# A change to a kernel

A Trainium2 kernel in Tile. Each change is traced through the code before it is run; then its result is given, and at the end why.

## The inputs

From the reference program:

~~~python
D_MODEL = 1024
BATCH = 1
SEQ = 512
DEPTH = 2
N_A = DEPTH // 2
N_B = DEPTH - N_A
HEAD_DIM = 64
MEM_LEN = 256
N_MEM_HEADS = 4
MEM_WIDTH = N_MEM_HEADS * HEAD_DIM
MIX_WIDTH = D_MODEL - MEM_WIDTH
CONV_CH = MIX_WIDTH
CONV_WIDTH = 31
N_FOX_HEADS = MIX_WIDTH // HEAD_DIM
D_FF = 2816
FFN_CONV_WIDTH = 3
BLOCK_Q = 128
RMS_EPS = 1e-6
LN_EPS = 1e-5
GRID_W = 64
CHUNK = 128
Q_BLOCK = 128
D_A = D_MODEL // 2
H_A = 8
HD_A = D_A // H_A
D_B = D_MODEL // 2
H_B = D_B // HEAD_DIM
KV_HEADS = 2
Q_PER_KV = H_B // KV_HEADS
D_KV = KV_HEADS * HEAD_DIM
ROPE_AXIS_DIM = HEAD_DIM // 2
ROPE_THETA = 10000.0
EPS = 1e-6
SPLITS = (D_A, D_A, D_A, D_B, D_KV, D_KV, D_B)
D_IN = sum(SPLITS)
D_MIX = D_A + D_B
_drawn_inputs = setup_inputs
def setup_inputs(seed=0):
    out = dict(first_inputs(seed))
    for name, value in second_inputs(seed + 1).items():
        if name != "x":
            out[name + "_2"] = value
    return out
def setup_inputs(seed=0):
    import zlib
    import numpy as np
    out = dict(_drawn_inputs(seed))
    spreads = {}
    factors = {'ln_b': 2.724, 'g_mem': 6.029, 'ln_a_b_2': 3.948, 'q_norm_g_2': 8.0, 'k_norm_g_2': 8.0}
    for name, (base, spread) in spreads.items():
        noise = np.random.default_rng([zlib.crc32(name.encode()), seed]).standard_normal(out[name].shape)
        drawn = base * np.exp(spread * noise) if base else spread * noise
        out[name] = __import__('jax').numpy.asarray(drawn.astype(out[name].dtype))
    for name, factor in factors.items():
        out[name] = (out[name] * factor).astype(out[name].dtype)
    return out
~~~

## The kernel

This version passes the check below. Parts that the changes do not touch are left out, as marked.

~~~python
from collections import deque
from contextlib import ExitStack
import concourse.bass as bass
import concourse.tile as tile
from concourse import mybir
from concourse._compat import with_exitstack
F32 = mybir.dt.float32
F32R = mybir.dt.float32r
I32 = mybir.dt.int32
AF = mybir.ActivationFunctionType
ALU = mybir.AluOpType
AX = mybir.AxisListType
ENG = mybir.EngineType
S = 512
D = 1024
KD = 8
MEM = 256
DFF = 2816
NP = DFF // 128
CH = 768
TAPS = 31
STEPS = 6
TAP0 = 4 * STEPS
NT = TAPS - TAP0
VW = S + 32
VAW = 256 + 12
RMS_EPS = 1e-6
LN_EPS = 1e-5
GROUPS = [list(range(0, 6)), list(range(6, 12)), list(range(12, 17)), list(range(17, 22))]
def ffn_steps():
    steps, todo = [], []
    for g, pairs in enumerate(GROUPS):
        for n, i in enumerate(pairs):
            steps.append(("pair", i))
            if n >= 1:
                steps += todo[:3]
                todo = todo[3:]
        steps += todo
        todo = [("down", g, m) for m in range(8)]
    return steps + todo
def weight_plan():
    plan = []
    def add(*names, cols=1024):
        plan.extend((n, cols) for n in names)
    for i in range(3):
        add(f"ga.{i}", f"gg.{i}")
# ... lines 47 to 51 left out
    for l in range(2):
# ... lines 53 to 61 left out
        for st in ffn_steps():
            if st[0] == "pair":
                add(f"ug{l}.{st[1]}", f"uv{l}.{st[1]}")
            else:
                add(f"dn{l}.{st[1]}.{st[2]}", cols=128 * len(GROUPS[st[1]]))
    for l in range(2):
        add(f"bk{l}")
        add(*[f"bq{l}.{t}" for t in range(4)])
        add(*[f"bw{l}.{c}" for c in range(4)])
        add(f"bv{l}", f"bh{l}.0", f"bh{l}.1", f"bh{l}.2", f"ws{l}", f"bh{l}.3")
        add(*[f"bu{l}.{t}" for t in range(4)])
        add(*[f"bg{l}.{t}" for t in range(4)])
        add(*[f"bo{l}.{m}" for m in range(8)])
    offs, at = {}, 0
    for name, cols in plan:
        offs[name] = (at, cols)
        at += 128 * cols
    return plan, offs, at
PLAN, OFFS, WTOTAL = weight_plan()
ORDER = [n for n, _ in PLAN]
PCOLS = [
    ("g_mix", 16), ("b_glu", 12), ("w_dw_a", 6 * NT), ("b_dw_a", 6), ("ln_g", 6), ("ln_b", 6),
    ("g_kv", 8), ("b_f", 1), ("fq", 3), ("fk", 3), ("g_mem", 8), ("g_ffn", 16), ("w_dw_f", 2 * 44 * 3), ("b_dw_f", 88),
    ("g_final", 8), ("pre_g", 16), ("post_g", 16), ("qn", 2), ("kn", 2), ("onehot", 12), ("sel", 2),
    ("lng2", 8), ("lnb2", 8),
]
POFF, _at = {}, 0
for _n, _w in PCOLS:
    POFF[_n] = (_at, _w)
    _at += _w
PTOTAL = _at
OPB = 34
YB = 16
FOXS = (3,)
WRAW = 3
WLO = 3
WHI = 4
THB = 4
GF = 2
WARM = 16
VB = 3
SUBS = 4
@with_exitstack
def two_blocks_kernel(ctx: ExitStack, tc: tile.TileContext, xT, memT, wflat, params, ident_d, mask_d,
                      rope, sbrow, pgrow, out):
    nc = tc.nc
    V, A, G, T = nc.vector, nc.scalar, nc.gpsimd, nc.tensor
    gp = ctx.enter_context(tc.tile_pool(name="gp", bufs=1))
    pp = ctx.enter_context(tc.tile_pool(name="pp", bufs=1, space=bass.MemoryType.PSUM))
    def op(dt=F32R, n="op"):
        return gp.tile([128, 512], dt, tag="op", name=n, bufs=OPB)
    def ps(tag, bufs):
        return pp.tile([128, 512], F32, tag=tag, name=tag, bufs=bufs)
    def ps_mm():
        return ps("mm", 4)
    def ps_s():
        return ps("s", 2)
    def ps_t():
        return ps("t", 2)
    def small(shape, n, bufs=4):
        return gp.tile(shape, F32, tag=n, name=n, bufs=bufs)
    prm = gp.tile([128, PTOTAL], F32, name="prm")
    gmix = gp.tile([128, 16], F32, name="gmix")
    ident = gp.tile([128, 128], F32, name="ident")
    identr = gp.tile([128, 128], F32R, name="identr")
    maskr = gp.tile([128, 128], F32R, name="maskr")
    mraw = op(F32, "mraw")[:, :128]
    ones = gp.tile([128, 128], F32, name="ones")
    onesr = gp.tile([128, 128], F32R, name="onesr")
    gfp = gp.tile([128, 8], F32, name="gfp")
    qg8 = gp.tile([128, 2], F32, name="qg8")
    x = [gp.tile([128, S], F32, name=f"x{k}") for k in range(KD)]
    def P(name, i=0, w=1):
        if name == "g_mix":
            return gmix[:, i:i + w]
        o = POFF[name][0] + i
        return prm[:, o:o + w]
    def tt(o, a, b, f):
        V.tensor_tensor(out=o, in0=a, in1=b, op=f)
    def stt(o, a, s, b, f0, f1):
        V.scalar_tensor_tensor(out=o, in0=a, scalar=s, in1=b, op0=f0, op1=f1)
    def ts(o, a, s1, f0, s2=None, f1=None):
        if f1 is None:
            V.tensor_scalar(out=o, in0=a, scalar1=s1, scalar2=None, op0=f0)
        else:
            V.tensor_scalar(out=o, in0=a, scalar1=s1, scalar2=s2, op0=f0, op1=f1)
    def act(o, a, f, **k):
        A.activation(out=o, in_=a, func=f, **k)
    def f32(ap):
        return ap.bitcast(F32)
    def mm(o, l, r, start, stop):
        T.matmul(out=o, lhsT=l, rhs=r, start=start, stop=stop)
    def mm3(o, lh, ll, rh, rl, start, stop):
        mm(o, lh, rh, start, False)
        mm(o, lh, rl, False, False)
        mm(o, ll, rh, False, stop)
# ... lines 158 to 160 left out
    def later(n, fn):
        delayed.append((clock[0] + n, fn))
    def tick():
        clock[0] += 1
        while delayed and min(d[0] for d in delayed) <= clock[0]:
            i = min(range(len(delayed)), key=lambda j: delayed[j][0])
            delayed.pop(i)[1]()
        if back:
            back.popleft()()
    def flush():
        while delayed:
            i = min(range(len(delayed)), key=lambda j: delayed[j][0])
            delayed.pop(i)[1]()
    def drain():
        while back or delayed:
            tick()
    def run(gen, n=None):
        for _ in gen:
            tick()
            if n is not None:
                n -= 1
                if n == 0:
                    return False
        return True
    def chain(gens):
        for g in gens:
            yield from g
    def split(src, hi, lo, n=0):
        A.copy(hi, src)
        if n:
            later(n, lambda: tt(lo, src, f32(hi), ALU.subtract))
        else:
            tt(lo, src, f32(hi), ALU.subtract)
    def split_scaled(src, s, hi, lo, n=0):
        act(hi, src, AF.Copy, scale=s)
        if n:
            later(n, lambda: stt(lo, src, s, f32(hi), ALU.mult, ALU.subtract))
        else:
            stt(lo, src, s, f32(hi), ALU.mult, ALU.subtract)
    wat = {"dma": 0, "split": 0}
    raws, parts = {}, {}
    def wdma_to(i):
        while wat["dma"] <= min(i, len(ORDER) - 1):
            n = wat["dma"]
            off, c = OFFS[ORDER[n]]
            raws[n] = gp.tile([128, 1024], F32, tag="wraw", name="wraw", bufs=WRAW)
            nc.sync.dma_start(out=raws[n][:, :c], in_=wflat[off:off + 128 * c].rearrange("(p c) -> p c", p=128))
            wat["dma"] += 1
    def wsplit_to(i):
        while wat["split"] <= min(i, len(ORDER) - 1):
            n = wat["split"]
            wdma_to(n)
            if ORDER[n][:2] in ("cd", "ws"):
                return
            c = OFFS[ORDER[n]][1]
            raw = raws.pop(n)
            hi = gp.tile([128, 1024], F32R, tag="whi", name="whi", bufs=WHI)
            lo = gp.tile([128, 1024], F32R, tag="wlo", name="wlo", bufs=WLO)
            split(raw[:, :c], hi[:, :c], lo[:, :c])
            parts[n] = hi, lo
            wat["split"] += 1
            wdma_to(n + 2)
    def raw_weights(name):
        i = ORDER.index(name)
        assert wat["split"] == i
        wdma_to(i + 2)
        wat["split"] += 1
        return raws.pop(i)
    def weights(name):
        i = ORDER.index(name)
        wsplit_to(i)
        return i, parts.pop(i)
    def mt(name, ops, evac, ks=None, ahead=2):
        i, (hi, lo) = weights(name)
        o = ps_mm()
        n = len(ops)
        w = ops[0][0].shape[-1]
        for e, k in enumerate(ks or range(n)):
            c = slice(k * 128, (k + 1) * 128)
            mm3(o[:, :w], hi[:, c], lo[:, c], ops[k][0], ops[k][1], e == 0, e == n - 1)
            if e == 1:
                wsplit_to(i + ahead)
            yield
        evac(o)
    def mts(names, ops, evacs):
        ws = []
        for n in names:
            i, w = weights(n)
            ws.append(w)
        os = [ps_mm() for _ in names]
        for k in range(KD):
            c = slice(k * 128, (k + 1) * 128)
            for (hi, lo), o in zip(ws, os):
                mm3(o, hi[:, c], lo[:, c], ops[k][0], ops[k][1], k == 0, k == KD - 1)
            yield
        wsplit_to(i + 2)
        for e, o in zip(evacs, os):
            e(o)
    def token_major(names, ops, width, per, evac, ahead=2):
        nb = ops[0][0].shape[-1] // 128
        os = [ps_mm() for _ in range(nb)]
# ... lines 262 to 273 left out
        for t in range(nb):
            evac(t, os[t])
    def token_blocks(names, ops, width, per, evac):
        ws = []
        for n in names:
# ... lines 279 to 292 left out
    def colsum(srcs, rhs, w=1):
        nb = srcs[0].shape[-1] // 128
        o = ps_t()
        ov = o[:, :nb * len(srcs) * w].rearrange("p (b s w) -> p b s w", b=nb, w=w)
        for s, src in enumerate(srcs):
            for b in range(nb):
                mm(ov[:, b, s, :], src[:, b * 128:(b + 1) * 128], rhs, True, True)
        return ov
    def rsqrt(o, v):
        n = v.shape[-1]
        i = gp.tile([128, 40], I32, tag="rsi", name="rsi", bufs=1)[:, :n]
        t = gp.tile([128, 40], F32, tag="rst", name="rst", bufs=1)[:, :n]
        ts(i, v.bitcast(I32), 1, ALU.logical_shift_right)
        ts(o.bitcast(I32), i, -1.0, ALU.mult, float(0x5F3759DF), ALU.add)
        for _ in range(3):
            tt(t, o, o, ALU.mult)
            stt(t, t, -0.5, v, ALU.mult, ALU.mult)
            stt(o, t, 1.5, o, ALU.add, ALU.mult)
    def spread_a(r, w=128):
        nb = r.shape[1]
        R = gp.tile([128, 4, 128], F32, tag="spread", name="spread", bufs=1)
        V.tensor_copy(R[:, :nb, :].rearrange("p b (g w) -> p b g w", w=w),
                      r.unsqueeze(3).to_broadcast([128, nb, 128 // w, w]))
        return R, nb
    def spread_b(Rn, dst):
        R, nb = Rn
        o = ps_t()
        for b in range(nb):
            T.transpose(out=o[:, b * 128:(b + 1) * 128], in_=R[:, b, :], identity=ident)
        A.copy(dst, o[:, :nb * 128])
    def rb_tile():
        return gp.tile([128, S], F32, tag="rb", name="rb", bufs=1)
    class Sq:
        def __init__(self, n=S, tag="ss"):
            self.ss = gp.tile([128, n], F32, tag=tag, name=tag, bufs=1)
            self.n = n
            self.first = True
        def add(self, src, n=0, **k):
            if self.first:
                act(self.ss, src, AF.Square, **k)
                self.first = False
                return
            q = gp.tile([128, S], F32, tag="sq", name="sq", bufs=2)[:, :self.n]
            act(q, src, AF.Square, **k)
            if n:
                later(n, lambda: tt(self.ss, self.ss, q, ALU.add))
            else:
                tt(self.ss, self.ss, q, ALU.add)
    class Norm:
        def __init__(self, sq, d=D, eps=RMS_EPS):
            self.sq, self.d, self.eps = sq, d, eps
        def a(self):
            c = colsum([self.sq.ss], ones[:, 0:1])[:, :, 0, 0]
            n = c.shape[-1]
            v = small([128, 4], "var")
            self.r = small([128, 4], "rs4")
            ts(v[:, :n], c, 1.0 / self.d, ALU.mult, self.eps, ALU.add)
            rsqrt(self.r[:, :n], v[:, :n])
            self.R = spread_a(self.r[:, :n].unsqueeze(2))
        def b(self, dst=None):
            self.rb = rb_tile() if dst is None else dst
            spread_b(self.R, self.rb)
    def feed(k, gname, gi, sq=None, h=None, n=0):
        h = h or (op(), op())
        split_scaled(x[k], P(gname, gi + k), h[0], h[1], n)
        if sq is not None:
            sq.add(x[k], n)
        return h
    def residual(hs, sq, gname, gi):
        def done(m, o):
            tt(x[m], x[m], o, ALU.add)
            hs.append(feed(m, gname, gi, sq, None, 1))
        return done
    HALVES = ((slice(0, 64), slice(64, 128)), (slice(64, 128), slice(0, 64)))
    def stack_hi(src, tiles, dup):
        for hh, (r, o) in enumerate(HALVES):
            t = tiles[2 * hh] if dup else tiles[hh]
            A.copy(t[r], src[r])
            if dup:
                A.copy(t[o], src[r])
    def stack_lo(src, tiles, dup):
        for hh, (r, o) in enumerate(HALVES):
            if dup:
                h, l = tiles[2 * hh], tiles[2 * hh + 1]
                tt(l[r], src[r], f32(h[r]), ALU.subtract)
                A.copy(l[o], f32(l[r]))
            else:
                t = tiles[hh]
                tt(t[o], src[r], f32(t[r]), ALU.subtract)
    class Pair:
        def __init__(self, wp, nks, value, mask, sink):
            self.wp, self.nks, self.value, self.mask, self.sink = wp, nks, value, mask, sink
            self.nj = nks[-1] // 128
            self.scale = None
        def begin(self):
            self.sums = small([128, 8], "sums", 3)
            self.p = [[None] * 4 for _ in range(2)]
            self.t, self.turned = [None] * 2, [None] * 2
        def scores(self, hh, i):
            nk = self.nks[i]
            self.s = ps_s()
            q = slice(i * 128, (i + 1) * 128)
            terms = self.terms[hh]
            for a, (st, mv) in enumerate(terms):
                mm(self.s[:, :nk], st[:, q], mv[:, :nk], a == 0, a == len(terms) - 1 and not self.mask)
            if self.mask:
                mm(self.s[:, nk - 128:nk], identr, maskr, False, True)
        def maxima(self, hh, i):
            self.nm = small([128, 1], "nmx")
            V.reduce_max(out=self.nm, in_=self.s[:, :self.nks[i]], axis=AX.X, negate=True)
            if self.scale:
                tt(self.nm, self.nm, self.scale(hh, i), ALU.mult)
        def exps(self, hh, i):
            nk = self.nks[i]
            p = self.wp.tile([128, nk], F32, tag=f"p{i}", name=f"p{i}", bufs=3)
            self.p[hh][i] = p
            c = 4 * hh + i
            act(p, self.s[:, :nk], AF.Exp, bias=self.nm, scale=self.scale(hh, i) if self.scale else 1.0,
                accum_out=self.sums[:, c:c + 1])
        def first(self, j):
            return next(i for i, nk in enumerate(self.nks) if nk > j * 128)
        def turn(self, hh, j):
            i0 = self.first(j)
            self.t[hh] = ps_t()
            for i in range(i0, 4):
                T.transpose(out=self.t[hh][:, (i - i0) * 128:(i - i0 + 1) * 128],
                            in_=self.p[hh][i][:, j * 128:(j + 1) * 128], identity=ident)
        def turn_out(self, hh, j):
            w = (4 - self.first(j)) * 128
            th = self.wp.tile([128, S], F32, tag="th", name="th", bufs=THB)[:, :w]
            if hh == 0:
                A.copy(th, self.t[hh][:, :w])
            else:
                V.tensor_copy(th, self.t[hh][:, :w])
            self.turned[hh] = th
        def product(self, j):
            if j == 0:
                self.o = ps_mm()
            v = self.value(j)
            i0 = self.first(j) * 128
            for hh, (r, _) in enumerate(HALVES):
                mm(self.o[r, i0:], v[:, r], self.turned[hh], j == 0, j == self.nj - 1)
        def sums_a(self):
            ri = small([128, 8], "rinv", 2)
            V.reciprocal(out=ri, in_=self.sums)
            self.R = spread_a(ri.rearrange("p (h b) -> p b h", h=2), 64)
        def sums_b(self):
            self.rb = self.wp.tile([128, S], F32, tag="arb", name="arb", bufs=1)
            spread_b(self.R, self.rb)
        def finish(self):
            on = self.wp.tile([128, S], F32, tag="on", name="on", bufs=1)
            tt(on, self.o, self.rb, ALU.mult)
            self.sink(on)
# ... lines 446 to 480 left out
            def value(j, t=t):
                c = slice(j * 256 + t * 128, j * 256 + (t + 1) * 128)
                return vs[:, c]
            def sink(on, t=t):
                outs[t] = (op(), op())
                split(on, outs[t][0], outs[t][1], 1)
            p = Pair(wp, [256] * 4, value, False, sink)
            def prep(p=p, t=t):
                qd = [qd_tile() for _ in range(4)]
                stack_hi(qs[t], qd, True)
                stack_lo(qs[t], qd, True)
                p.terms = [[(qd[2 * hh + a], ks[t][:, hh * 256:(hh + 1) * 256]) for a in range(2)]
                           for hh in range(2)]
# ... lines 494 to 497 left out
    wp0 = ln0.enter_context(tc.tile_pool(name="l0", bufs=1, reuse_waits="tile"))
    dp = ln0.enter_context(tc.tile_pool(name="dram", bufs=1, space=bass.MemoryType.DRAM))
    part = ExitStack()
    wp = part.enter_context(tc.tile_pool(name="l0a", bufs=1, reuse_waits="tile"))
# ... lines 502 to 518 left out
    sq = Sq()
    norm = Norm(sq)
# ... lines 521 to 523 left out
    mrb = wp0.tile([128, MEM], F32, name="mrb")
    def mem_feed(c):
        hi, lo = op(), op()
        for a in range(2):
            cs = slice(a * MEM, (a + 1) * MEM)
            m_sq.add(mem_raw[c][:, cs])
            split_scaled(mem_raw[c][:, cs], P("g_mem", 2 * c + a), hi[:, cs], lo[:, cs])
            mem_ops.append((hi[:, cs], lo[:, cs]))
# ... lines 532 to 536 left out
    def load(i):
        raws4[i] = wp0.tile([128, 4, VW - 4], F32, tag="vr", name="vr", bufs=3)
        for r in range(4):
            nc.gpsimd.dma_start(out=raws4[i][32 * r:32 * r + 32, :, :],
                                in_=parked[i].rearrange("(g c) n -> c g n", g=4)[:, :, r:r + VW - 4])
# ... lines 542 to 556 left out
    def last_taps(i, v):
        def tap(n):
            if n == 0:
                vc.append(op(F32, "vc"))
            y = vc[i]
            src, w = v[:, TAP0 + n:TAP0 + n + S], P("w_dw_a", i * NT + n)
            if n == 0:
                act(y, src, AF.Identity, scale=w, bias=P("b_dw_a", i))
            else:
                stt(y, src, w, y, ALU.mult, ALU.add)
        taps.extend([lambda n=n: tap(n) for n in range(NT)])
    centre = {}
    vq = Sq()
    def centre_c():
        centre["c"] = colsum([vc[0]], ones[:, 0:1])[:, :, 0, 0]
    def centre_a():
        mu = small([128, 4], "mu")
        ts(mu, centre["c"], 1.0 / 128, ALU.mult)
        centre["R"] = spread_a(mu.unsqueeze(2))
    def centre_b():
        centre["b"] = op(F32, "mub")
        spread_b(centre["R"], centre["b"])
    def centred(i):
        tt(vc[i], vc[i], centre["b"], ALU.subtract)
        if i == 0:
            moments(0)
    def moments(i):
        vq.add(vc[i])
        if i:
            tt(vs, vs if i > 1 else vc[0], vc[i], ALU.add)
    def gated(i, oa, og):
        v = wp0.tile([128, VW], F32, tag="v", name="v", bufs=VB)
        V.memset(v[:, :30], 0.0)
        V.memset(v[:, S + 30:], 0.0)
        g = wp0.tile([128, S], F32, tag="gg", name="gg", bufs=1)
# ... lines 592 to 595 left out
        d = dp.tile([128, VW], F32, tag="vd", name="vd", bufs=6)
# ... lines 597 to 607 left out
        for _ in range(WARM):
# ... lines 609 to 614 left out
        ws = [weights(n)[1] for n in ("ga.0", "gg.0")]
# ... lines 616 to 645 left out
    back.extend([lambda c=c: mem_feed(c) for c in range(4)])
# ... lines 647 to 650 left out
    def gate(i):
        pair = []
        yield from mt(f"ga.{i}", h, pair.append)
        yield from mt(f"gg.{i}", h, pair.append)
        gated(i, *pair)
# ... lines 656 to 660 left out
    def mem_key(l):
        def evac(o):
            kf = wp0.tile([128, MEM], F32, tag="mkf", name="mkf", bufs=2)
            tt(kf, o[:, :MEM], mrb, ALU.mult)
            kt = op()
            memk[l].append(kt)
            t = [kt[:, :MEM], kt[:, MEM:]]
            later(28 * l, lambda: stack_hi(kf, t, False))
            later(28 * l + 1, lambda: stack_lo(kf, t, False))
        return evac
    def mem_value(l, ahead=2):
        def evac(t, o):
            cs = slice(t * 256, (t + 1) * 256)
            act(memv[l][:, cs], o[:, :256], AF.Copy, scale=m_norm.r[:, t:t + 1])
        return token_major([f"mv{l}.{c}" for c in range(2)], mem_ops, 256, 4, evac, ahead)
    def queries(to, alloc, nm):
        def evac(o):
            q = alloc()
            stt(q, o, 0.125, nm.rb, ALU.mult, ALU.mult)
            to.append(q)
        return evac
    qs = []
    to_q = queries(qs, lambda: wp0.tile([128, S], F32, tag="qm", name="qm", bufs=2), norm)
# ... lines 684 to 692 left out
    def fill(n, s):
        if n == 0 and s == 4:
            pairs[1].prep()
        if taps:
            taps.popleft()()
        run(gates, GF)
    attention(pairs, fill)
    for _ in gates:
# ... lines 701 to 704 left out
    with tc.manual_schedule():
# ... lines 706 to 720 left out
        R = spread_a(dm.unsqueeze(2))
# ... lines 722 to 729 left out
        R = spread_a(r.unsqueeze(2))
# ... lines 731 to 737 left out
        hs, sq = [], Sq()
        done = residual(hs, sq, "g_ffn", 0)
        gen = mts(["o0.0", "o0.1"], mixed, [lambda o, m=m: done(m, o) for m in range(2)])
        def normed(i):
            if i >= SUBS:
                tt(vc[i], vc[i], dmb, ALU.subtract)
            stt(vc[i], vc[i], P("ln_g", i), lnb, ALU.mult, ALU.mult)
            act(vc[i], vc[i], AF.Silu, bias=P("ln_b", i))
            hl = op(), op()
            A.copy(hl[0], vc[i])
            mixed.append(hl)
        def normed_lo(i):
            hl = mixed[2 + i]
            tt(hl[1], vc[i], f32(hl[0]), ALU.subtract)
# ... lines 752 to 768 left out
    def ffn(l, h, sq, done):
        with tc.tile_pool(name=f"ffn{l}", bufs=1, reuse_waits="tile") as wp:
# ... lines 771 to 773 left out
            def half(i, hf, o):
                wn = ("ug", "uv")[hf]
                w = POFF["w_dw_f"][0] + (l * 44 + hf * NP + i) * 3
                u = wp.tile([128, S], F32, tag=wn, name=wn, bufs=2)
                y = wp.tile([128, S], F32, tag="y" + wn, name="y" + wn, bufs=2)
# ... lines 779 to 781 left out
                def taps():
                    stt(y[:, 1:], u[:, :S - 1], prm[:, w + 1:w + 2], y[:, 1:], ALU.mult, ALU.add)
                    stt(y[:, 2:], u[:, :S - 2], prm[:, w:w + 1], y[:, 2:], ALU.mult, ALU.add)
                    if hf == 0:
                        act(y, y, AF.Silu, bias=P("b_dw_f", l * 44 + i))
                        return
                    stt(y, y, P("b_dw_f", l * 44 + NP + i), ys[i, 0], ALU.add, ALU.mult)
                    ops[i] = [wp.tile([128, S], F32R, tag="yop", name="yop", bufs=YB) for _ in range(2)]
                    split(y, ops[i][0], ops[i][1], 1)
# ... lines 791 to 816 left out
    h, sq1 = [], Sq()
    ffn(0, hs, sq, residual(h, sq1, "g_mix", 8))
    with tc.tile_pool(name="l1", bufs=1, reuse_waits="tile") as wp:
        norm = Norm(sq1)
        qs, hold = [], []
        to_q = queries(qs, lambda: wp.tile([128, S], F32, tag="qm", name="qm", bufs=2), norm)
# ... lines 823 to 825 left out
        gen = mt("qm1.1", h, to_q)
# ... lines 827 to 830 left out
        Q = []
        to_Q = queries(Q, lambda: op(F32, "qf"), norm)
        def last_query():
            for k, _ in enumerate(mt("q.5", h, to_Q)):
                feed(k, "g_kv", 0, None, h[k], 1)
                yield
        qgen = chain([mt(f"q.{t}", h, to_Q) for t in range(5)] + [last_query()])
        def qd_tile():
            return wp.tile([128, S], F32R, tag="qd", name="qd", bufs=6)
# ... lines 840 to 842 left out
        def fill(n, s):
            if n == 0 and s == 4:
                pairs[1].prep()
            run(qgen, 2)
# ... lines 847 to 849 left out
        y = wp.tile([128, S], F32, tag="th", name="fy", bufs=THB)
        e = wp.tile([128, S], F32, tag="th", name="fe", bufs=THB)
        u = wp.tile([128, S], F32, tag="th", name="fu", bufs=THB)
        cum = wp.tile([128, S], F32, tag="th", name="fc", bufs=THB)
        ch = wp.tile([128, S], F32R, tag="p3", name="ch", bufs=3)
        st = wp.tile([128, S], F32, name="st")
        kx = [wp.tile([128, S], F32R, name=f"kx{i}") for i in range(4)]
        fr = gp.tile([128, 4, 128], F32, tag="spread", name="spread", bufs=1)
        V.memset(fr, 0.0)
        def gates():
            o = ps_t()
            for b in range(4):
                T.transpose(out=o[:, b * 128:(b + 1) * 128], in_=fr[:, b, :], identity=ident)
            ts(y, o, P("b_f"), ALU.add)
            stt(e, y, -1.0, y, ALU.mult, ALU.min)
            act(e, e, AF.Exp)
        def logs():
            ts(u, e, 1.0, ALU.add)
            stt(e, u, -1.0, e, ALU.add, ALU.subtract)
            act(u, u, AF.Ln)
        def sums():
            tt(u, u, e, ALU.subtract)
            stt(y, y, 0.0, u, ALU.min, ALU.subtract)
            V.memset(e, 1.0)
            V.tensor_tensor_scan(out=cum, data0=e, data1=y, initial=0.0, op0=ALU.mult, op1=ALU.add)
            A.copy(ch, cum)
            tt(cum, cum, f32(ch), ALU.subtract)
        def rows():
            for n, o in (("fq", st), ("fk", y)):
                ts(o, f32(ch), P(n, 1), ALU.mult, P(n, 0), ALU.add)
                stt(o, cum, P(n, 2), o, ALU.mult, ALU.add)
            for i, t in enumerate(kx):
                r = HALVES[i % 2][1]
                A.copy(t[r], y[r])
        val = [[None] * 2 for _ in range(3)]
        def value(c):
            def evac(t, o):
                if t % 2 == 0:
                    val[c][t // 2] = op(F32, "val")
                cs = slice((t % 2) * 256, (t % 2) * 256 + 256)
                act(val[c][t // 2][:, cs], o[:, :256], AF.Copy, scale=norm.r[:, t:t + 1])
                if c == 0:
                    ts(fr[:, t, :].rearrange("p (g w) -> p g w", w=16)[:, :, :12],
                       o[:, 256:VAW].unsqueeze(1).to_broadcast([128, 8, 12]), norm.r[:, t:t + 1], ALU.mult)
            return evac
# ... lines 895 to 900 left out
        K = []
        def key(o):
            kf = wp.tile([128, S], F32, tag="qm", name="kf", bufs=2)
            tt(kf, o, norm.rb, ALU.mult)
            K.append(kf)
# ... lines 906 to 910 left out
        def fox(p):
            def value(j):
                c = (j % 2) * 256 + (p % 2) * 128
                return val[p // 2][j // 2][:, c:c + 128]
            def sink(on):
                mixed.append((op(), op()))
                split(on, *mixed[-1], 1)
            pair = Pair(wp, [128, 256, 384, 512], value, True, sink)
            def prep():
                ks = [wp.tile([128, S], F32R, tag="ks", name="ks", bufs=4) for _ in range(2)]
# ... lines 921 to 942 left out
        for _ in pairs[0].prep():
            pass
        nexts = {}
        hs, sq = [], Sq()
        done = residual(hs, sq, "g_ffn", 8)
        outk = []
        ogen = mts(["o1.0", "o1.1"], mixed, [lambda o, m=m: done(m, o) for m in range(2)])
        def fill(n, s):
            p = n + 1
            if s == 0 and p < 6:
                nexts[p] = pairs[p].prep()
            if run(kgen, 2 if s in FOXS and n < 5 else 1):
                if n >= 5 and len(outk) < 6:
                    outk.append(next(ogen))
                tick()
            if p in nexts:
                next(nexts[p], None)
        attention(pairs, fill)
        flush()
        run(ogen)
    for m in range(2, 8):
        run(mt(f"o1.{m}", mixed, lambda o: done(m, o)))
    h, sq1, sq2 = [], Sq(), Sq(tag="ss2")
    def final(m, o):
        tt(x[m], x[m], o, ALU.add)
        hl = (op(), op())
        split_scaled(x[m], gfp[:, m:m + 1], hl[0], hl[1], 1)
        sq1.add(x[m], 1)
        sq2.add(x[m], 2, scale=P("g_final", m))
        h.append(hl)
    ffn(1, hs, sq, final)
    class NormTwo:
        def a(self):
            c = colsum([sq1.ss, sq2.ss], ones[:, 0:1])[:, :, :, 0]
            v = small([128, 4], "var")
            rf = small([128, 4], "rs4")
            ts(v, c[:, :, 0], 1.0 / D, ALU.mult, RMS_EPS, ALU.add)
            rsqrt(rf, v)
            v = small([128, 4], "var")
            r = small([128, 4], "rs4")
            ts(v, c[:, :, 1], 1.0 / D, ALU.mult)
            tt(v, v, rf, ALU.mult)
            tt(v, v, rf, ALU.mult)
            ts(v, v, RMS_EPS, ALU.add)
            rsqrt(r, v)
            tt(r, r, rf, ALU.mult)
            self.r, self.rf = r, rf
            self.R = spread_a(r.unsqueeze(2))
        def b(self):
            self.rb = rb_tile()
            spread_b(self.R, self.rb)
            self.R = spread_a(self.rf.unsqueeze(2))
        def c(self):
            self.rbf = wp.tile([128, S], F32, name="rbf")
            spread_b(self.R, self.rbf)
    for l in range(2):
        with tc.tile_pool(name=f"b{l}", bufs=1, reuse_waits="tile") as wp:
            def work(tag, bufs=1, dt=F32):
                return wp.tile([128, S], dt, tag=tag, name=tag, bufs=bufs)
            cos, sin = work("cos"), work("sin")
            sbt = wp.tile([128, 4, 128], F32, name="sbt")
            nc.sync.dma_start(out=cos, in_=rope[:, :S])
            nc.sync.dma_start(out=sin, in_=rope[:, S:])
            nc.sync.dma_start(out=sbt, in_=sbrow[l].rearrange("p (t i) -> p t i", t=4))
            norm = NormTwo() if l == 0 else Norm(sq1)
            sqs, Qs, kd = [], [], []
            kraw = []
            def turned(qg, dst, dup):
                d = {}
                def s0():
                    d["sw"] = work("sw", 2)
                    V.stream_shuffle(out=d["sw"], in_=qg, mask=[(j + 16) % 32 for j in range(32)])
                def s1():
                    tt(qg, qg, cos, ALU.mult)
                    tt(d["sw"], d["sw"], sin, ALU.mult)
                def s2():
                    tt(qg, qg, d["sw"], ALU.add)
                    d["t"] = [op() for _ in range(4 if dup else 2)]
                    dst.append(d["t"])
                    stack_hi(qg, d["t"], dup)
                def s3():
                    stack_lo(qg, d["t"], dup)
                return [s0, s1, s2, s3]
            def squares(o):
                q = op(F32, "rsq")
                act(q, o, AF.Square)
                sqs.append(q)
            def key(o):
                raw = op(F32, "raw")
                act(raw, o, AF.Copy, scale=P("kn", l))
                squares(o)
                kraw.append(raw)
            def query(o):
                raw = op(F32, "raw")
                act(raw, o, AF.Copy, scale=qg8[:, l:l + 1])
                squares(o)
                back.extend(turned(raw, Qs, False))
            if l == 0:
                run(mt("bk0", h, key))
                flush()
                norm.a()
                for t in range(4):
                    run(mt(f"bq0.{t}", h, query))
                    if t == 0:
                        norm.b()
                    if t == 1:
                        norm.c()
            else:
                gen = mts([f"bk{l}", f"bq{l}.0", f"bq{l}.1"], h, [key, query, query])
                for k in range(KD + 1):
                    if k < KD:
                        update(k)
                    if k:
                        update_lo(k - 1)
                        next(gen)
                next(gen, None)
                norm.a()
                run(mt(f"bq{l}.2", h, query))
                norm.b()
                run(mt(f"bq{l}.3", h, query))
            fac = small([128, 4, 10], "fac", 1)
            fr = small([128, 4, 10], "fr", 1)
            def head_norms():
                c = colsum(sqs, P("sel", 0, 2), 2)
                r2 = small([128, 4], "r2", 1)
                tt(r2, norm.r, norm.r, ALU.mult)
                ts(fac, c.rearrange("p b s w -> p b (s w)"), 1.0 / 64, ALU.mult)
                tt(fac, fac, r2.unsqueeze(2).to_broadcast([128, 4, 10]), ALU.mult)
                ts(fac, fac, RMS_EPS, ALU.add)
                rsqrt(fr.rearrange("p b s -> p (b s)"), fac.rearrange("p b s -> p (b s)"))
                tt(fac, fr, norm.r.unsqueeze(2).to_broadcast([128, 4, 10]), ALU.mult)
            def key_scale():
                R = spread_a(fac[:, :, 0:2], 64)
                f = work("sw", 2)
                def s1():
                    spread_b(R, f)
                def s2():
                    tt(kraw[0], kraw[0], f, ALU.mult)
                return [s1, s2] + turned(kraw[0], kd, True)
            va = []
            mv4 = small([128, 4, 2], "mv4", 1)
            rv4 = small([128, 4], "rv4", 1)
            rs4 = small([128, 4], "rn4", 1)
            def gate_value(t, o):
                v = wp.tile([128, S], F32, tag=f"p{t}", name="va", bufs=3)
                va.append(v)
                act(v, o, AF.Copy, scale=norm.r[:, t:t + 1])
                def stats():
                    bs = small([128, 6], "bs")
                    V.bn_stats(out=bs, in_=v)
                    V.bn_aggr(out=mv4[:, t, :], in_=bs)
                back.append(stats)
            def gate_scale():
                ts(rv4, mv4[:, :, 1], RMS_EPS, ALU.add)
                rsqrt(rs4, rv4)
            def gate_norm(t):
                ts(va[t], va[t], mv4[:, t, 0:1], ALU.subtract, rs4[:, t:t + 1], ALU.mult)
            gen = token_major([f"bw{l}.{c}" for c in range(4)], h, 512, 2, gate_value)
            run(gen, 3)
            head_norms()
            back.extend(key_scale())
            run(gen)
            back.append(gate_scale)
            back.extend([lambda t=t: gate_norm(t) for t in range(4)])
            vv = []
            def attn_value(o):
                vt = work("vt")
                tt(vt, o, norm.rb, ALU.mult)
                def turn():
                    o = ps_t()
                    for b in range(4):
                        T.transpose(out=o[:, b * 128:(b + 1) * 128], in_=vt[:, b * 128:(b + 1) * 128], identity=ident)
                    vv.append(op(F32, "vv"))
                    A.copy(vv[0], o)
                later(2, turn)
            run(mt(f"bv{l}", h, attn_value))
            gb = []
            def gate_b(o):
                g = op(F32, "gate")
                tt(g, o, norm.rb, ALU.mult)
                act(g, g, AF.Silu)
                gb.append(g)
            z = []
            def spatial():
                w = raw_weights(f"ws{l}")
                o = ps_mm()
                ov = o.rearrange("p (t i) -> p t i", t=4)
                for t in range(4):
                    for e, r in enumerate(HALVES[0]):
                        c = (2 * t + e) * 128
                        mm(ov[r, t, :], ones[:, :64], w[:, c:c + 128], True, True)
                for t in range(4):
                    stt(sbt[:, t, :], ov[:, t, :], P("lnb2", 4 * l + t), sbt[:, t, :], ALU.mult, ALU.add)
                yield
                for t in range(4):
                    z.append(op(F32, "z"))
                    o = ps_mm()
                    for cc in range(4):
                        for e, r in enumerate(HALVES[0]):
                            c = (2 * t + e) * 128
                            mm(o[r, cc * 128:(cc + 1) * 128], va[cc][:, t * 128 + e * 64:t * 128 + e * 64 + 64],
                               w[:, c:c + 128], True, True)
                    stt(z[t].rearrange("p (c i) -> p c i", c=4), o.rearrange("p (c i) -> p c i", c=4),
                        P("lng2", 4 * l + t), sbt[:, t, :].unsqueeze(1).to_broadcast([128, 4, 128]),
                        ALU.mult, ALU.add)
                    yield
            for t in range(4):
                if t == 3:
                    while back:
                        tick()
                    run(spatial())
                run(mt(f"bh{l}.{t}", h, gate_b))
# ... lines 1155 to 1157 left out
            def gate_u(t):
                def evac(o):
                    u = work("u")
                    tt(u, o, norm.rb, ALU.mult)
                    tt(z[t], z[t], u, ALU.mult)
                return evac
            def gate_a(t):
                def evac(o):
                    g = work(f"g{t}") if t > 1 else work(("cos", "sin")[t])
                    tt(g, o, norm.rb, ALU.mult)
                    ga.append(g)
                return evac
            def finish_a(t):
                act(ga[t], ga[t], AF.Silu)
                tt(z[t], z[t], ga[t], ALU.mult)
                ya[t] = (op(), op())
                split(z[t], ya[t][0], ya[t][1], 1)
            pairs = []
            for t in range(4):
                def value(j):
                    cs = slice(j * 128, (j + 1) * 128)
                    return vv[0][:, cs]
                def sink(on, t=t):
                    tt(on, on, gb[t], ALU.mult)
                    yb[t] = (op(), op())
                    split(on, yb[t][0], yb[t][1], 1)
                p = Pair(wp, [512] * 4, value, False, sink)
                p.terms = [[(Qs[t][hh], kd[0][2 * hh + a]) for a in range(2)] for hh in range(2)]
                p.scale = lambda hh, i, t=t: fac[:, i, 2 * t + 2 + hh:2 * t + 3 + hh]
                pairs.append(p)
            jobs = chain([mt(f"bu{l}.{t}", h, gate_u(t)) for t in range(4)]
                         + [mt(f"bg{l}.{t}", h, gate_a(t)) for t in range(4)])
            if l == 0:
                for k in range(KD):
                    back.append(lambda k=k: stt(x[k], x[k], P("g_final", k), norm.rbf, ALU.mult, ALU.mult))
            def fill(n, s):
                if run(jobs, 2):
                    tick()
                if n == 4 and s < 4:
                    if s == 0:
                        run(jobs)
                    finish_a(s)
            attention(pairs, fill)
            drain()
            kin = [4, 5, 6, 0, 1, 2, 3, 7]
            ops = ya + yb
            if l == 0:
                sq, sq1 = Sq(), Sq()
                og, h = [], []
                def out_tile(m):
                    def evac(o):
                        g = op(F32, "og")
                        sq.add(o, 1)
                        act(g, o, AF.Copy, scale=P("post_g", m))
                        og.append(g)
                    return evac
                for m in range(8):
                    run(mt(f"bo0.{m}", ops, out_tile(m), kin))
                flush()
                post = Norm(sq)
                post.a()
                post.b()
                def update(k):
                    tt(og[k], og[k], post.rb, ALU.mult)
                    tt(x[k], x[k], og[k], ALU.add)
                    h.append((op(), op()))
                    act(h[k][0], x[k], AF.Copy, scale=P("pre_g", 8 + k))
                def update_lo(k):
                    stt(h[k][1], x[k], P("pre_g", 8 + k), f32(h[k][0]), ALU.mult, ALU.subtract)
                    sq1.add(x[k])
                continue
            pg = [op(F32, "pg") for _ in range(2)]
            for hf in range(2):
                nc.sync.dma_start(out=pg[hf], in_=pgrow[:, hf * 512:(hf + 1) * 512])
                ts(pg[hf], pg[hf], -1.0 / 8192, ALU.mult)
            xt = [work(f"p{i % 4}", 3) for i in range(8)]
            for t in range(4):
                for hf in range(2):
                    o = ps_t()
                    for k in range(4):
                        T.transpose(out=o[:, k * 128:(k + 1) * 128], in_=x[4 * hf + k][:, t * 128:(t + 1) * 128],
                                    identity=ident)
                    A.copy(xt[2 * t + hf], o)
            og = [[None] * 2 for _ in range(4)]
            osq = small([128, 8], "osq", 1)
            def out_half(hf, t, o):
                c = 2 * t + hf
                j = gp.tile([128, S], F32, tag="sq", name="sq", bufs=2)
                act(j, o, AF.Square, accum_out=osq[:, c:c + 1])
                og[t][hf] = work("sw", 2) if hf else op(F32, "og")
                tt(og[t][hf], o, pg[hf], ALU.mult)
            def out_rows(t):
                r, q = small([128, 1], "or"), small([128, 1], "oq")
                v = osq[:, 2 * t + 1:2 * t + 2]
                ts(v, v, 1.0 / D, ALU.mult, osq[:, 2 * t:2 * t + 1], ALU.add)
                i = small([128, 1], "ov").bitcast(I32)
                ts(i, v.bitcast(I32), 1, ALU.logical_shift_right)
                ts(r.bitcast(I32), i, -1.0, ALU.mult, float(0x5F3759DF), ALU.add)
                for c in (3.0, 12.0, 768.0):
                    ts(q, r, r, ALU.mult, v, ALU.mult)
                    ts(r, q, c, ALU.subtract, r, ALU.mult)
                for hf in range(2):
                    g = og[t][hf]
                    stt(g, g, r, xt[2 * t + hf], ALU.mult, ALU.add)
                    nc.sync.dma_start(out=out[t * 128:(t + 1) * 128, hf * 512:(hf + 1) * 512], in_=g)
            ops = [ops[k] for k in kin]
            run(token_major([f"bo1.{c}" for c in range(4)], ops, 512, 2, lambda t, o: out_half(0, t, o)))
            ws = []
            for c in range(4):
                i = ORDER.index(f"bo1.{4 + c}")
                if i in parts:
                    hi, lo = parts.pop(i)
                    ws += [(hi[:, k * 512:(k + 1) * 512], lo[:, k * 512:(k + 1) * 512]) for k in range(2)]
                    continue
                wdma_to(i)
                raw = raws.pop(i)
                wdma_to(i + 2)
                for kk in range(2):
                    hl = op(), op()
                    split(raw[:, kk * 512:(kk + 1) * 512], hl[0], hl[1])
                    ws.append(hl)
            for t in range(4):
                ts(osq[:, 2 * t:2 * t + 1], osq[:, 2 * t:2 * t + 1], 1.0 / D, ALU.mult, RMS_EPS, ALU.add)
            with tc.manual_schedule():
                for t in range(4):
                    b = slice(t * 128, (t + 1) * 128)
                    o = ps_mm()
                    for k in range(KD):
                        mm3(o, ops[k][0][:, b], ops[k][1][:, b], ws[k][0], ws[k][1], k == 0, k == KD - 1)
                    out_half(1, t, o)
                    out_rows(t)
def _layout(inputs):
    import numpy as np
    a = {k: np.asarray(v) for k, v in inputs.items()}
    def ktile(w):
        k, m = w.shape
        return w.reshape(k // 128, 128, m).transpose(1, 0, 2).reshape(128, -1)
# ... lines 1295 to 1325 left out
    for l in range(2):
# ... lines 1327 to 1331 left out
        for i in range(NP):
            c[f"ug{l}.{i}"] = ktile(wu[:, i * 128:(i + 1) * 128])
            c[f"uv{l}.{i}"] = ktile(wu[:, DFF + i * 128:DFF + (i + 1) * 128])
        for g, pairs in enumerate(GROUPS):
            rows = wd[pairs[0] * 128:(pairs[-1] + 1) * 128]
            for m in range(8):
# ... lines 1338 to 1362 left out
    def cols(v):
        return v.reshape(-1, 128).T
# ... lines 1365 to 1371 left out
    p["b_f"] = np.tile(np.concatenate([a["b_f"], np.zeros(4, f)]), 8)[:, None]
    p["fq"] = np.tile(np.repeat(np.array([[1, 0, 0], [1, 0, 0], [0, 1, 0], [0, 0, 1]], f), 16, axis=0), (2, 1))
    p["fk"] = np.tile(np.repeat(np.array([[0, -1, 0], [0, 0, -1], [1, 0, 0], [1, 0, 0]], f), 16, axis=0), (2, 1))
# ... lines 1375 to 1397 left out
def kernel(**inputs):
# ... lines 1399 to 1405 left out
    for name, v in _layout(inputs).items():
        v = _np.ascontiguousarray(v)
        arrays[f"in_{name}_dram"] = v
        args.append(nc.dram_tensor(f"in_{name}_dram", v.shape, _mybir.dt.from_np(v.dtype), kind="ExternalInput").ap())
    args.append(nc.dram_tensor("out_0_dram", (S, D), _mybir.dt.float32, kind="ExternalOutput").ap())
# ... lines 1411 to 1415 left out
~~~

## The check

Each version is built for the chip and then run in the instruction-level simulator with its race detector on. The run must end, and the outputs must be finite and agree with the reference within bounds. A version can fail by a data race, a semaphore race, a deadlock, NaN or inf, wrong values, a read of memory that it has not written, or a refusal by the build. The simulator fills memory that was never written with NaN and refuses most reads of bytes that still belong to an earlier tile. Tile gives a tile its slot at its first write; tiles of one tag take their slots in the order in which the code first writes them, while other ready work may be reordered; a deadlock over slots is found when the kernel is built.

## Change 1, to the kernel above

~~~diff
--- before.py
+++ after.py
@@ -101,6 +101,9 @@
 WARM = 16
 VB = 3
 SUBS = 4
+NHT = 3
+NPRE = 0
+TURN = 4
 @with_exitstack
 def two_blocks_kernel(ctx: ExitStack, tc: tile.TileContext, xT, memT, wflat, params, ident_d, mask_d,
                       rope, sbrow, pgrow, out):
@@ -1048,14 +1051,35 @@
                     if t == 1:
                         norm.c()
             else:
-                gen = mts([f"bk{l}", f"bq{l}.0", f"bq{l}.1"], h, [key, query, query])
-                for k in range(KD + 1):
-                    if k < KD:
-                        update(k)
-                    if k:
-                        update_lo(k - 1)
-                        next(gen)
-                next(gen, None)
+                with tc.manual_schedule():
+                    for m in range(8 - NHT, 8):
+                        out_half(m, cuts[0])
+                    turn = out_norm(cuts[0])
+                    for m in range(8 - NHT, 8):
+                        out_half(m, cuts[1])
+                        if m == 8 - NHT:
+                            turn()
+                            update(0, cuts[0])
+                    turn = out_norm(cuts[1])
+                    ws = []
+                    for n in ("bk1", "bq1.0", "bq1.1"):
+                        ws.append(weights(n)[1])
+                    os = [ps_mm() for _ in ws]
+                    for cs in cuts:
+                        for k in range(KD):
+                            if k < KD - 1:
+                                update(k + 1, cs)
+                            update_lo(k, cs)
+                            c = slice(k * 128, (k + 1) * 128)
+                            for (hi, lo), o in zip(ws, os):
+                                mm3(o[:, cs], hi[:, c], lo[:, c], h[k][0][:, cs], h[k][1][:, cs], k == 0, k == KD - 1)
+                            if cs is cuts[0] and k == TURN:
+                                turn()
+                        if cs is cuts[0]:
+                            update(0, cuts[1])
+                wsplit_to(ORDER.index("bq1.1") + 2)
+                for e, o in zip((key, query, query), os):
+                    e(o)
                 norm.a()
                 run(mt(f"bq{l}.2", h, query))
                 norm.b()
@@ -1211,20 +1235,49 @@
                         act(g, o, AF.Copy, scale=P("post_g", m))
                         og.append(g)
                     return evac
-                for m in range(8):
+                for m in range(8 - NHT):
                     run(mt(f"bo0.{m}", ops, out_tile(m), kin))
                 flush()
-                post = Norm(sq)
-                post.a()
-                post.b()
-                def update(k):
-                    tt(og[k], og[k], post.rb, ALU.mult)
-                    tt(x[k], x[k], og[k], ALU.add)
-                    h.append((op(), op()))
-                    act(h[k][0], x[k], AF.Copy, scale=P("pre_g", 8 + k))
-                def update_lo(k):
-                    stt(h[k][1], x[k], P("pre_g", 8 + k), f32(h[k][0]), ALU.mult, ALU.subtract)
-                    sq1.add(x[k])
+                cuts = (slice(0, 256), slice(256, 512))
+                ws = []
+                for m in range(8 - NHT, 8):
+                    i, w = weights(f"bo0.{m}")
+                    ws.append(w)
+                wsplit_to(i + NPRE)
+                og.extend([op(F32, "og") for _ in range(NHT)])
+                rb = rb_tile()
+                def out_half(m, cs):
+                    o = ps_mm()[:, :256]
+                    hi, lo = ws[m - 8 + NHT]
+                    for e, k in enumerate(kin):
+                        c = slice(k * 128, (k + 1) * 128)
+                        mm3(o, hi[:, c], lo[:, c], ops[k][0][:, cs], ops[k][1][:, cs], e == 0, e == KD - 1)
+                        tick()
+                    q = gp.tile([128, S], F32, tag="sq", name="sq", bufs=2)[:, :256]
+                    act(q, o, AF.Square)
+                    tt(sq.ss[:, cs], sq.ss[:, cs], q, ALU.add)
+                    act(og[m][:, cs], o, AF.Copy, scale=P("post_g", m))
+                def out_norm(cs):
+                    class Half:
+                        ss = sq.ss[:, cs]
+                    norm = Norm(Half)
+                    norm.a()
+                    return lambda: norm.b(rb[:, cs])
+                def update(k, cs):
+                    if len(h) == k:
+                        h.append((op(), op()))
+                    tt(og[k][:, cs], og[k][:, cs], rb[:, cs], ALU.mult)
+                    tt(x[k][:, cs], x[k][:, cs], og[k][:, cs], ALU.add)
+                    act(h[k][0][:, cs], x[k][:, cs], AF.Copy, scale=P("pre_g", 8 + k))
+                    ss = sq1.ss[:, cs]
+                    if k == 0:
+                        act(ss, x[k][:, cs], AF.Square)
+                        return
+                    q = gp.tile([128, S], F32, tag="sq", name="sq", bufs=2)[:, :256]
+                    act(q, x[k][:, cs], AF.Square)
+                    G.tensor_tensor(out=ss, in0=ss, in1=q, op=ALU.add)
+                def update_lo(k, cs):
+                    stt(h[k][1][:, cs], x[k][:, cs], P("pre_g", 8 + k), f32(h[k][0][:, cs]), ALU.mult, ALU.subtract)
                 continue
             pg = [op(F32, "pg") for _ in range(2)]
             for hf in range(2):
~~~

### Trace

1. Hunks in the diff's order.
   - Constants: `NHT = 3`, `NPRE = 0`, `TURN = 4`.
   - Start of the l = 1 pass: `mts` over bk1, bq1.0 and bq1.1 is replaced by a `tc.manual_schedule()` block. It holds three `out_half` calls on columns 0:256 and three on 256:512, two `out_norm` calls, `update`/`update_lo` per half, and direct `mm3` into three `mm` banks. Among the tags it touches are `mm`, `t`, `sq`, `ss`, `op`, `rb`, `spread`, `whi` and `wlo`.
   - End of the l = 0 pass: only m = 0..4 go through `mt`. Weights for m = 5..7 are fetched and held in `ws`, three `og` tiles and one `rb` tile are created, and `out_half`, `out_norm`, `update` and `update_lo` are defined by half. The square sum of x moves to `sq1.ss[:, cs]`, partly through `G.tensor_tensor`.

2. Constants. 8 - NHT = 5, so m runs 5, 6, 7 and `ws[m - 8 + NHT]` gives indices 0, 1, 2. `wsplit_to(i + 0)` finds bo0.7 already split and does nothing. This closes.

3. Do the closures still see the l = 0 objects when called at l = 1? `ws`, `ops`, `og`, `h`, `sq` and `sq1` are locals of the kernel function. At l = 1 nothing printed before the block rebinds them. `sqs, Qs, kd = [], [], []` uses other names, and `norm = NormTwo() if l == 0 else Norm(sq1)` takes the same `sq1`. `ws = []` comes after the sixth `out_half`, and the later `def out_half(hf, t, o)` and `og = [[None] * 2 ...]` come after the block. The six calls therefore read ws[0..2] of bo0.5..bo0.7. `norm` inside `out_norm` is local. This closes.

4. Weight slots. `mt("bo0.4")` splits up to bo0.6 after its second group, and `weights("bo0.7")` takes another slot once bo0.4's lo is read. Three lo tiles and three hi tiles are then held (WLO = 3, WHI = 4). bk1's split is traced after all six `out_half` calls, so its lo slot waits only for matmuls traced earlier. bk1, bq1.0 and bq1.1 then hold three lo slots, and the next split, `wsplit_to(ORDER.index("bq1.1") + 2)`, stands after their matmuls. This closes.

5. PSUM. `out_half` takes one `mm` bank each time, start at e = 0, stop at e = 7, 256 columns. In the `os` banks, columns 0:256 run k = 0..7 to the end before columns 256:512 start. The second half's start at k = 0 clears the bits of the whole bank, but not its data, as the Trainium skill's PSUM page says. The first group is already complete, so nothing adds to it afterwards. This closes.

6. Pool `op` (34 slots). At `update(0, cuts[0])` the live tiles are ops 16, og 8 and h[0] 2, which makes 26. After the last `out_half` the 16 ops tiles go free, and h grows to 16 beside og 8, which makes 24. Hence no shortage from these.

7. GpSimd. `G.tensor_tensor(out=ss, in0=ss, in1=q, op=ALU.add)` has SBUF operands only (`sq1.ss` and a `sq` tile), F32, so it is legal. Successive adds work on the same partitions, so each Q7 core stays on its own rows. This closes.

8. Half norms. `Half.ss` is `sq.ss[:, cs]`, 256 columns, so `colsum` gives nb = 2. `spread_a` fills R[:, :2, :], and `spread_b` writes `o[:, :256]` to `rb[:, cs]`, 256 wide. Shapes agree. The half of `sq.ss` read was written by m = 0 (`act(self.ss, src, AF.Square)`), by the delayed adds up to m = 4 (flushed by `flush()`), and by the three `out_half` adds.

9. Tag `ss`. `sq, sq1 = Sq(), Sq()` in the l = 0 branch is unchanged, and `Sq.__init__` has `tag="ss"` and `gp.tile([128, n], F32, tag=tag, name=tag, bufs=1)`. Both sums share one slot. Before the change, every access of `sq.ss` ended with the column sum in `post.a()`, and `sq1.ss` was first written in `update_lo(0)`, later. Does the new order keep this?
   - `out_half(5..7, cuts[0])`: `tt(sq.ss[:, cs], sq.ss[:, cs], q, ALU.add)` on 0:256.
   - `out_norm(cuts[0])`: reads `sq.ss[:, 0:256]`.
   - m = 5, cuts[1]: `out_half` reads and writes `sq.ss[:, 256:512]`, then `turn()`, then `update(0, cuts[0])`.
   - `update` with k = 0: `act(ss, x[k][:, cs], AF.Square)` with ss = `sq1.ss[:, 0:256]`. This is the first write of `sq1.ss`, and it asks for the single `ss` slot.
   - m = 6 and m = 7, cuts[1]: `tt(sq.ss[:, 256:512], ...)` again. `out_norm(cuts[1])` then reads `sq.ss[:, 256:512]`.
   Hence `sq.ss` has three more users traced after the first write of the tile meant to replace it.

10. Could the slot be free all the same? The columns differ, but the slot is granted per tile, and a tile is released only when all its accessors are done. The first write of `sq1.ss` thus needs the adds of m = 6 and 7 and the second column sum to finish.

11. Could those run first? The block is under `with tc.manual_schedule():`, so the traced order is the order of issue. On ScalarE, the Square into `sq1.ss` stands before `act(q, o, AF.Square)` of `out_half(6, cuts[1])`. The add on VectorE into `sq.ss` needs that q. So the cycle is: Square into `sq1.ss` → release of `sq.ss` → add of m = 6 → q of m = 6 → ScalarE behind the first Square. The manual schedule fixes ScalarE's order, so nothing on it can pass. Freely reordered work could have escaped this, by putting m = 6 and 7 ahead.

12. Remaining places. The `rb` slot (bufs=1) is first written by `turn()` after the l = 0 readers of the old `norm.rb`. The l = 1 `norm.b()` takes it again after the last `update`. The `sq` tag (bufs=2) has each q read right after it is written. `spread` is read by the first `turn()` before the second `out_norm` writes it. The second `turn()` comes after k = 4 of the first half, before `update(0, cuts[1])`. These close.

13. Weighing. Numerics, banks and names close. The `ss` tag with one slot does not: `sq1.ss` asks for it while `sq.ss` still has later users, and the fixed order keeps those users behind the request. That is met on every schedule the block allows, and a slot cycle is found when the kernel is built. The forecast is a deadlock. The only doubt is how much freedom `manual_schedule` leaves the builder.

Verdict before the run: it deadlocks (chance of passing: 6 in 100).

### Result

The version deadlocked.

~~~text
DeadlockException: Deadlock detected!
Tile wraw_11804 (needed by I-11805, InstDMACopy from kernel.py::210) is waiting for a slot of tag 'wraw' (without tag= or offset=, a tile's tag is its name) of pool 'gp' (bufs=3); all of that tag's slots are held by wraw_11521, wraw_11550, wraw_11798.
Tile ss_11367 (needed by I-11714, InstActivation from kernel.py::152) is waiting for a slot of tag 'ss' (without tag= or offset=, a tile's tag is its name) of pool 'gp' (bufs=1); all of that tag's slots are held by ss_11366.
If the tiles on a line above must be live at the same time, raise bufs= for their tag or give some of them another tag.
  line 1464, in kernel: with _tile.TileContext(nc) as tc:
~~~

## Trying a fix

Steps 9 to 11 found this fault: `ss_11367` is `sq1.ss`, wanted by the Square I-11714, and `ss_11366` is `sq.ss`, holding the only slot. The `wraw_11804` line likely follows, its predecessors' splits queueing behind that Square. Tag `ss2`, unused since `NormTwo.a`, separates them.

~~~diff
--- before.py
+++ after.py
@@ -1227,5 +1227,5 @@
             ops = ya + yb
             if l == 0:
-                sq, sq1 = Sq(), Sq()
+                sq, sq1 = Sq(), Sq(tag="ss2")
                 og, h = [], []
                 def out_tile(m):
~~~

`sq1.ss` now takes the `ss2` slot, last read by the column sums of `NormTwo.a`, so its first Square no longer waits for `sq.ss`, and `norm.a()` reads it through the same object. The pool gains no bytes, since `ss2` already has a [128, 512] slot. The `op`, `mm`, `whi` and `wlo` counts stay as traced. The remaining risk is a second fault inside the manual block, above all in the weight splits, which the first deadlock hid. Chance of passing: 86 in 100.

The patched version passed the check.

The run confirms that a slot of its own for `sq1.ss` ends the deadlock, and that no second fault stood behind it for this check; the patched version was not run on a chip. The patch cures the fault and gives up no part of the change. Since `wraw` was left alone, the pass also bears out that its wait was a consequence, which the try called likely. No other printed place needs mending.

## Why change 1 failed

A tile gets a slot only when the tag has one free, and a slot is freed for the whole tile, once its last user in any column range is done. Tile's slot rule and the message give this. Before the change `post.a()` made the last read of `sq.ss` before `update_lo(0)` first wrote `sq1.ss`, so one `ss` slot served both.

On a chip. The build stops while the instructions are being ordered, so no program exists and nothing reaches a chip.

The trace in hindsight. Steps 9 to 11 decided it and hold: the users of `sq.ss` left after the first write of `sq1.ss`, the slot tied to the whole tile, and ScalarE's order. The run of change 1 settled the doubt in step 13, since `manual_schedule` did not let the later users go ahead. Step 4 counted `whi` and `wlo` but not `wraw`, which the message names as a second waiting tag; the patched version passed with `wraw` unchanged. No deciding step rested on left-out lines.

To carry over. When a change interleaves work under a manual schedule, look at each tag whose slots can all be held when a new tile of it is first written. The remaining users, in any column range, of the tile that must give up its slot must neither stand behind that first write in its engine's order nor depend on work that does.
